# A change to a kernel

A Trainium2 kernel in raw Bass. Each change is traced through the code before it is run; then its result is given, and at the end why.

## The inputs

From the reference program:

~~~python
D_MODEL = 2048
BATCH = 1
SEQ = 256
DEPTH = 2
PLE_DIM = 256
N_BRANCH = 3
BRANCH_W = D_MODEL // 2
W_A = BRANCH_W
S5_GROUP = 16
S5_GROUPS = W_A // S5_GROUP
S5_STATE = 64
S5_DT_MIN = 0.001
S5_DT_MAX = 0.1
W_B = BRANCH_W
HY_ORDER = 2
HY_EMB = 33
HY_FF = 64
HY_DECAY_TARGET = 0.01
HY_FAST_DECAY = 0.3
HY_SLOW_DECAY = 1.5
MLA_HEADS = BRANCH_W // 128
MLA_NOPE = 128
MLA_ROPE = 64
MLA_V = 128
MLA_Q_LORA = D_MODEL // 4
MLA_KV_LORA = D_MODEL // 4
W_C = MLA_HEADS * MLA_V
ROPE_BASE = 10000.0
Q_BLOCK = 128
LN_EPS = 1e-5
RMS_EPS = 1e-6
DEEPNORM_ALPHA = (2 * DEPTH) ** 0.25
DEEPNORM_BETA = (8 * DEPTH) ** -0.25
SPLIT_SIZES = (W_A, W_A, 3 * W_B, W_B, MLA_Q_LORA, MLA_KV_LORA, MLA_ROPE, W_C,
               N_BRANCH * D_MODEL, D_MODEL)
N_IN = sum(SPLIT_SIZES)
kernel_name = "hybrid_s5_hyena_mla_deepnorm_encoder"
~~~

The reference program's inputs, by name, type and shape:

~~~text
x: float32 [1, 256, 2048]
p: float32 [2, 1, 256, 256]
positions: int32 [1, 256]
w_in: float32 [2, 2048, 16448]
s5_lambda_re: float32 [2, 2, 64, 64]
s5_lambda_im: float32 [2, 2, 64, 64]
s5_log_dt: float32 [2, 2, 64]
s5_b_re: float32 [2, 2, 64, 64, 16]
s5_b_im: float32 [2, 2, 64, 64, 16]
s5_c_re: float32 [2, 2, 64, 16, 64]
s5_c_im: float32 [2, 2, 64, 16, 64]
s5_d: float32 [2, 1024]
s5_w_glu: float32 [2, 1024, 1024]
s5_b_glu: float32 [2, 1024]
hy_conv_w: float32 [2, 3, 3072]
hy_conv_b: float32 [2, 3072]
hy_w1: float32 [2, 33, 64]
hy_b1: float32 [2, 64]
hy_w2: float32 [2, 64, 64]
hy_b2: float32 [2, 64]
hy_freq: float32 [2, 2, 64]
hy_w3: float32 [2, 64, 4096]
hy_b3: float32 [2, 4096]
hy_bias: float32 [2, 2, 1024]
mla_q_norm: float32 [2, 512]
mla_w_uq: float32 [2, 512, 1536]
mla_kv_norm: float32 [2, 512]
mla_w_ukv: float32 [2, 512, 2048]
w_lift: float32 [2, 3, 1024, 2048]
w_out: float32 [2, 2048, 2048]
w_ple: float32 [2, 256, 2048]
ln_g: float32 [2, 2048]
ln_b: float32 [2, 2048]
~~~

## The kernel

This version passes the check below. Parts that the changes do not touch are left out, as marked.

~~~python
import math
from contextlib import ExitStack
import numpy as np
import concourse.bass as bass
from concourse import mybir
F32 = mybir.dt.float32
F32R = mybir.dt.float32r
I32 = mybir.dt.int32
ALU = mybir.AluOpType
ACT = mybir.ActivationFunctionType
AX = mybir.AxisListType.X
P = 128
T = 256
D = 2048
# ... lines 15 to 17 left out
WT = W // P
# ... lines 19 to 21 left out
DIRS = 2
PAIRS = 4
COLS = WT * DIRS * PAIRS
CHUNKS = 4
CW = 512
STEP = 4
HOPS = T // STEP
SEG = HOPS + 2
# ... lines 30 to 67 left out
FILLS = {
# ... lines 69 to 73 left out
    "hyc":  [4, 4, 6, 4, 18, 18, 18, 18],
    "lift": [4, 4, 4, 4, 0, 0, 0, 0],
    "ple":  [5, 5, 8, 8, 2, 2, 2, 2],
# ... lines 77 to 83 stand in the diff
def nth(layer, stage, bank, n):
    before = sum(FILLS[s][bank] for s in STAGES[:STAGES.index(stage)])
    return layer * PER_LAYER[bank] + (before + 1) + n
def read_out(layer, stage, bank, n):
    return nth(layer, stage, bank, n) + 1
def columns(*parts):
    at, out = 0, {}
    for name, n in parts:
# ... lines 92 to 103 stand in the diff
    def did(self, ins):
        ins.then_inc(self.sem, 1)
        self.n += 1
    def wait(self, back=0):
        self.eng.wait_ge(self.sem, self.base + (self.n - back))
# ... lines 109 to 118 left out
def trunk(nc, x, blocks, lp, ln, bc, w1, w2, b3, decay, feats, pT, pos, angles, consts, out):
    with ExitStack() as ctx:
        def sb(name, cols, parts=P, dt=F32):
            return ctx.enter_context(nc.sbuf_tensor(name, [parts, cols], dt))
        def sem(name):
            return ctx.enter_context(nc.semaphore(name))
        XX = sb("XX", 2 * DT * T, dt=F32R)
        XH, XL = XX[:, 0:DT * T], XX[:, DT * T:2 * DT * T]
        ring = sb("ring", RING * HALF)
        WH, WL = sb("WH", BLK, dt=F32R), sb("WL", BLK, dt=F32R)
        CON = sb("CON", CP_N)
        PAR = sb("PAR", LP_N)
        LNP = sb("LNP", 2 * DT)
        ANG = sb("ANG", 2)
# ... lines 133 to 139 stand in the diff
        def area(at, n):
            return ARENA[:, at * T:(at + n) * T]
        def parts(name, at, n):
            return nc.alloc_sbuf_tensor_at(name, [P, n * T], F32R, offset=arena_at + at * T * 4)[:]
        def group(buf, i):
            return buf[:, i * 4 * T:(i + 1) * 4 * T]
        def split(ap, n):
            return ap.rearrange("p (n w) -> p n w", n=n)
        def con(name):
            return CON[:, CP[name][0]:CP[name][1]]
# ... lines 150 to 158 left out
        ident, ones, half_pi, token4 = con("ident"), con("ones"), ANG[:, 1:2], con("token4")
# ... lines 160 to 164 left out
        U4 = area(73, 8)
        T1, T2, V = area(65, 4), area(69, 4), area(81, 4)
        SP = area(85, 5)[:, 0:16 * SEG]
        TH, R4, RR = (area(85, 5)[:, 16 * SEG + i * COLS:16 * SEG + (i + 1) * COLS] for i in range(3))
        E, ET, F, M = area(90, 8), area(98, 4), area(102, 10), area(112, 2)
# ... lines 170 to 175 stand in the diff
        LRAW, GRAW = area(65, 3)[:, 0:640], area(68, 3)[:, 0:640]
        PA, PB = area(71, 1), area(72, 1)
        YAH, YAL, SIG = parts("YAH", 73, 8), parts("YAL", 81, 8), area(89, 8)
        SQ = area(121, 8)
        RS = area(113, 2)
        PR = area(71, 2)
# ... lines 182 to 208 left out
        def tiles(buf, at, n, w=T):
            return buf[:, at:at + n * w].rearrange("p (n w) -> p n w", w=w)
        bank = [ctx.enter_context(nc.psum_tensor(f"bank{b}", [P, CW], F32)) for b in range(8)]
        w_loaded = [sem(f"w_loaded{s}") for s in range(RING)]
        w_used = [sem(f"w_used{s}") for s in range(RING)]
        wh_ready = [sem(f"wh_ready{q}") for q in range(4)]
        parts_used = [sem(f"parts_used{q}") for q in range(4)]
        xh_ready, xl_ready = sem("xh_ready"), sem("xl_ready")
        yh_ready, yl_ready = sem("yh_ready"), sem("yl_ready")
        psum_full = [sem(f"psum_full{b}") for b in range(8)]
        psum_free = [sem(f"psum_free{b}") for b in range(8)]
        x_loaded = [sem(f"x_loaded{i}") for i in range(GROUPS)]
        consts_loaded, pos_loaded, params_loaded, bc_loaded = sem("consts_loaded"), sem("pos_loaded"), sem("params_loaded"), sem("bc_loaded")
        setup_step, zeroed, b3_free = sem("setup_step"), sem("zeroed"), sem("b3_free")
        late_loaded = sem("late_loaded")
        b3_loaded, b3_cleared = sem("b3_loaded"), sem("b3_cleared")
        dec_loaded, dec_free = sem("dec_loaded"), sem("dec_free")
        dve_step, act_step = sem("dve_step"), sem("act_step")
        rope_arg, rope_ready = sem("rope_arg"), sem("rope_ready")
# ... lines 228 to 234 stand in the diff
        gelu_ready, z_ready, glu_done = sem("gelu_ready"), sem("z_ready"), sem("glu_done")
        sq_ready, latent_ready, qk_ready = sem("sq_ready"), sem("latent_ready"), sem("qk_ready")
        max_ready, prob_ready = sem("max_ready"), sem("prob_ready")
        arg_ready, hid_ready = sem("arg_ready"), sem("hid_ready")
        taps_ready, abs_ready, ed_ready = sem("taps_ready"), sem("abs_ready"), sem("ed_ready")
        sums_ready = sem("sums_ready")
        z_in, yf_ready, yb_ready = sem("z_in"), sem("yf_ready"), sem("yb_ready")
        direct_ready = sem("direct_ready")
        mix_ready, mixh_ready, ples_ready = sem("mix_ready"), sem("mixh_ready"), sem("ples_ready")
        root_ready = sem("root_ready")
        var_ready, res_ready = sem("var_ready"), sem("res_ready")
        stored = sem("stored")
        u_scratch = nc.dram_tensor("u_scratch", (DEPTH, WT, P, T), F32).ap()
        y_scratch = nc.dram_tensor("y_scratch", (WT, P, T), F32).ap()
        block = ctx.enter_context(nc.Block())
        def load_number(layer, block_, turn=0, per=0):
# ... lines 251 to 253 left out
        def split_number(layer, block_, turn=0, per=0):
# ... lines 255 to 269 left out
        def make_wh(act, half, layer, *which):
            act.wait_ge(w_loaded[slot(which[0], half)], load_number(layer, *which) * 16)
            for q in (2 * half, 2 * half + 1):
                act.wait_ge(parts_used[q], split_number(layer, *which))
                nc.scalar.activation(wh[q], raw(which[0], q), ACT.Copy).then_inc(wh_ready[q], 1)
        def make_wl_quarter(q, layer, *which):
            nc.vector.wait_ge(wh_ready[q], split_number(layer, *which))
            nc.vector.tensor_tensor(wl[q], raw(which[0], q), wh[q].bitcast(F32),
                                    ALU.subtract).then_inc(w_used[slot(which[0], q // 2)], 1)
        def make_wl(eng, vec, layer, *which, halves=(0, 1)):
            for half in halves:
                for q in (2 * half, 2 * half + 1):
                    eng.wait_ge(wh_ready[q], split_number(layer, *which))
                    vec.tensor_tensor(wl[q], raw(which[0], q), wh[q].bitcast(F32),
                                      ALU.subtract).then_inc(w_used[slot(which[0], half)], 1)
        @block.sync
        def _(sp):
            flat = blocks.rearrange("l b h p n -> (l b h) p n")
            for s in (0, 1):
                sp.dma_start(slots[s], flat[s]).then_inc(w_loaded[s], 16)
            for i in range(GROUPS):
                sp.dma_start(group(RES, i), group(x, i)).then_inc(x_loaded[i], 16)
            for s in (2, 3):
                sp.dma_start(slots[s], flat[s]).then_inc(w_loaded[s], 16)
            with sp.Fori(1, DEPTH * HALVES // RING) as turn:
                for s in range(RING):
                    sp.wait_ge(w_used[s], turn * 2)
                    sp.dma_start(slots[s], flat[turn * RING + s]).then_inc(w_loaded[s], 16)
            for s in range(2):
                sp.wait_ge(w_used[s], DEPTH * HALVES // RING * 2)
                sp.dma_start(slots[s], flat[s]).then_inc(w_loaded[s], 16)
            for i in range(GROUPS):
                for b in (2 * i, 2 * i + 1):
                    sp.wait_ge(psum_free[b], read_out(DEPTH - 1, "out", b, 1))
# ... lines 304 to 306 left out
        def _(pool):
# ... lines 308 to 310 left out
            pool.dma_start(PAR[:], lp[0]).then_inc(params_loaded, 16)
            pool.wait_ge(x_loaded[GROUPS - 1], 16)
            pool.dma_start(CON[:], consts).then_inc(consts_loaded, 16)
            pool.sem_inc(y4_free, 1)
            with pool.Fori(0, DEPTH) as layer:
# ... lines 316 to 318 left out
                pool.dma_start(area(49, 16), bc[layer]).then_inc(bc_loaded, 16)
                for m in range(WT):
                    pool.wait_ge(psum_free[m % 2], read_out(layer, "ax", m % 2, m // 2))
# ... lines 322 to 324 left out
                    by_step = u_scratch[layer, m].rearrange("(q g) (t c) -> t g q c", q=PAIRS, t=STEP)
                    for t in range(STEP):
                        pool.dma_start(split(U4[32 * t:32 * t + 32, m * T:(m + 1) * T], PAIRS), by_step[t]).then_inc(u4_loaded, 16)
                with pool.Fori(0, WT) as ct:
                    pool.wait_ge(psum_free[7], read_out(layer, "s5", 7, ct))
# ... lines 330 to 338 stand in the diff
                pool.dma_start(FE[0:33, :], feats).then_inc(late_loaded, 16)
                for c in range(CHUNKS):
                    if c:
                        pool.wait_ge(psum_free[7], read_out(layer, "hyc", 7, hyc((c - 1) // 2, "taps", (c - 1) % 2, 7)))
# ... lines 343 to 347 left out
                    if c == 0:
                        pool.wait_ge(psum_full[5], nth(layer, "mla", 5, 8))
                    elif c == 2:
                        pool.wait_ge(psum_free[7], read_out(layer, "hyc", 7, hyc(0, "inv", 1, 7)))
# ... lines 352 to 355 left out
                pool.dma_start(PAR[:], lp[layer + 1]).then_inc(params_loaded, 16)
                pool.dma_start(PTI, pT[layer]).then_inc(late_loaded, 16)
                pool.wait_ge(late_loaded, layer * 64 + 64)
        def round_phase(dve, st, src, k, r, last=None):
            v = nc.vector
            st.did(v.tensor_scalar(k, src, INV_2PI, MAGIC, ALU.mult, ALU.add)); st.wait()
            st.did(v.tensor_scalar(k, k, -MAGIC, None, ALU.add)); st.wait()
            st.did(v.scalar_tensor_tensor(out=r, in0=k, scalar=-PI_1, in1=src, op0=ALU.mult, op1=ALU.add)); st.wait()
# ... lines 364 to 371 left out
        def _(dve):
            v = nc.vector
            S = [SP0[:, i * COLS:(i + 1) * COLS] for i in range(12)]
            lre, lim, ldt = (PAR[:, LP[name][0]:LP[name][1]] for name in ("lam_re", "lam_im", "log_dt"))
            def step_sizes(sa):
                k, r, e, dt = S[0], S[1], S[2], S[3]
                sa.did(v.tensor_scalar(k, ldt, 1 / math.log(2), MAGIC, ALU.mult, ALU.add)); sa.wait()
                sa.did(v.tensor_scalar(k, k, -MAGIC, None, ALU.add)); sa.wait()
                sa.did(v.scalar_tensor_tensor(out=r, in0=k, scalar=-LN2_1, in1=ldt, op0=ALU.mult, op1=ALU.add)); sa.wait()
# ... lines 381 to 394 left out
            def step_angles(sa):
                dt, a, th = S[3], S[5], S[6]
                sa.did(v.tensor_tensor(a, lre, dt, ALU.mult)); sa.wait()
                sa.did(v.tensor_tensor(S[7], lim, dt, ALU.mult)); sa.wait()
# ... lines 399 to 413 left out
            for i in range(GROUPS):
                dve.wait_ge(xh_ready, i + 1)
                v.tensor_tensor(group(XL, i), group(RES, i), group(XH, i).bitcast(F32), ALU.subtract).then_inc(xl_ready, 1)
# ... lines 417 to 421 left out
            with dve.Fori(0, DEPTH) as layer:
                st = Steps(dve, dve_step, layer, DVE_STEPS)
                full = lambda b, s, n: dve.wait_ge(psum_full[b], nth(layer, s, b, n))
                out_of = lambda b, s, n: dve.wait_ge(psum_free[b], read_out(layer, s, b, n))
                free = lambda ins, b: ins.then_inc(psum_free[b], 1)
# ... lines 427 to 453 left out
                st.did(v.tensor_tensor(S[4], lre, lre, ALU.mult)); st.wait()
                st.did(v.tensor_tensor(S[5], lim, lim, ALU.mult)); st.wait()
# ... lines 456 to 460 left out
                st.did(v.tensor_tensor(S[6], S[2], lim, ALU.mult)); st.wait()
# ... lines 462 to 464 left out
                st.did(v.tensor_tensor(S[7], S[0], lim, ALU.mult)); st.wait()
                st.did(v.tensor_tensor(S[6], S[6], S[7], ALU.subtract)); st.wait()
# ... lines 467 to 478 left out
                st.did(v.tensor_tensor(lr[2], PA[:, 0:COLS], PB[:, 0:COLS], ALU.subtract)); st.wait()
# ... lines 480 to 483 left out
                def product(a, b, o, n, minus, plus):
# ... lines 485 to 488 left out
                    st.did(v.tensor_tensor(o_r, pa, pb, ALU.subtract)); st.wait()
# ... lines 490 to 501 left out
                for r in range(2):
                    for d in range(2):
                        for raw_, tab, n in ((LRAW, LE, 4), (GRAW, GT, 5)):
                            src = raw_[:, r * 5 * COLS:(r * 5 + n) * COLS].rearrange("p (k c d q) -> p d c q k", k=n, d=2, q=PAIRS)[:, d]
                            dst = tab.rearrange("p (c r d q k) -> p r d c q k", r=2, d=2, q=PAIRS, k=n)[:, r, d]
                            if (d == 0) == (n == 4):
                                src = src[:, :, :, ::-1]
# ... lines 509 to 522 left out
                with dve.Fori(0, WT) as ct:
                    st.enter(ct, DVE_S5_STEPS)
                    def add_block(j):
                        tile_ = PROJ[:, bass.ds(ct * (8 * T) + j * T, T)]
                        dve.wait_ge(moved, layer * (9 * WT) + (ct * WT + (j + WT + 1)))
                        free(v.tensor_tensor(tile_, tile_, bank[j % 2][:, 0:T], ALU.add), j % 2)
# ... lines 529 to 544 left out
                    wl_for(0, 1)
                    st.did(v.tensor_tensor(terms(half(T2, 1), 4), bi, l_r, ALU.mult))
                    wl_for(0, 2)
# ... lines 548 to 553 stand in the diff
                    st.wait()
                    for g in range(2):
                        v.tensor_tensor(own(E, 1, g), flat(half(T2, 0), g), flat(half(T2, 1), g), ALU.add).then_inc(e_ready, 1)
                    wl_for(0, 3)
                    turns = TH[:, bass.ds(ct * 8, 8)].unsqueeze(2).to_broadcast([P, 8, HOPS])
                    hops = token4.unsqueeze(1).to_broadcast([P, 8, HOPS])
                    dve.wait_ge(e_ready, layer * (4 * WT) + (ct * 4 + 4))
# ... lines 561 to 565 left out
                    add_block(0)
                    st.wait()
                    v.tensor_tensor(half(CS, 1), half(T2, 1), half(T2, 0), ALU.subtract).then_inc(frac_ready, 1)
                    st.did(v.tensor_tensor(terms(T1, 5), cr, g_r, ALU.mult))
                    dve.wait_ge(frac_ready, layer * WT + (ct + 1))
                    wl_for(1, 2)
# ... lines 572 to 577 stand in the diff
                        if g:
                            st.wait()
                        wl_for(2, g)
                    st.did(v.tensor_tensor(terms(T1, 5), cr, g_i, ALU.mult))
                    wl_for(2, 2)
                    add_block(1)
                    st.did(v.tensor_tensor(terms(T2, 5), ci, g_r, ALU.mult))
                    wl_for(2, 3)
                    st.wait()
                    for g in range(2):
                        v.scalar_tensor_tensor(out=own(F, 1, g), in0=flat(ft[0], g), scalar=-1.0, in1=flat(ft[1], g),
                                               op0=ALU.mult, op1=ALU.subtract).then_inc(f_ready, 1)
                        wl_for(3, g)
                    wl_for(3, 2)
                    add_block(2)
                    wl_for(3, 3)
# ... lines 594 to 596 left out
                    full(2, "s5", ct)
                    st.did(v.tensor_tensor(half(T1, 0), cos_, bank[2][:, :], ALU.mult))
                    wl_for(4, 0)
                    free(v.tensor_tensor(half(T1, 1), sin_, bank[2][:, :], ALU.mult), 2)
                    wl_for(4, 1)
                    add_block(3)
                    full(3, "s5", ct)
                    st.did(v.tensor_tensor(half(T2, 0), cos_, bank[3][:, :], ALU.mult))
                    wl_for(4, 2)
# ... lines 606 to 612 stand in the diff
                    out_of(2, "s5", ct)
                    st.did(v.tensor_tensor(half(V, 1), half(T2, 0), half(T1, 1), ALU.subtract))
                    wl_for(5, 1)
                    add_block(4)
                    two = lambda b: b.rearrange("p (r c) -> p r c", r=2)
                    st.wait()
                    for d in range(2):
                        way = slice(None) if d == 0 else slice(None, None, -1)
                        seg = slice(d * T, (d + 1) * T)
# ... lines 622 to 634 stand in the diff
                    v.tensor_tensor(state(0), by_seg(half(V, 0)), by_seg(half(T2, 1)), ALU.subtract).then_inc(s_ready, 1)
                    wl_for(6, 2)
                    v.tensor_tensor(state(1), by_seg(half(T2, 0)), by_seg(half(V, 1)), ALU.add).then_inc(s_ready, 1)
                    wl_for(6, 3)
# ... lines 639 to 654 stand in the diff
                    free(v.tensor_scalar(rs, bank[4 + i][:, 0:T], 1 / 512, 1e-6, ALU.mult, ALU.add), 4 + i)
                    out_of(4 + i, "mla", 0)
# ... lines 657 to 670 left out
                def rotate(x1, x2, n, o1, o2, t1, t2):
# ... lines 672 to 674 left out
                    st.did(v.tensor_tensor(o1, t1, t2, ALU.subtract)); st.wait()
# ... lines 676 to 686 left out
                v.tensor_tensor(YAL, U, YAH.bitcast(F32), ALU.subtract).then_inc(yl_ready, 1)
# ... lines 688 to 767 left out
                def even_odd(o, c):
# ... lines 769 to 774 left out
                    v.tensor_tensor(ED[:, 2 * CW:4 * CW], b, f, ALU.subtract).then_inc(ed_ready, 1)
# ... lines 776 to 943 left out
                def low_part(i):
                    dve.wait_ge(xh_ready, layer * GROUPS + (GROUPS + i + 1))
                    v.tensor_tensor(group(XL, i), group(RES, i), group(XH, i).bitcast(F32), ALU.subtract).then_inc(xl_ready, 1)
# ... lines 947 to 980 left out
        def _(act):
# ... lines 982 to 988 left out
            for i in range(GROUPS):
                act.wait_ge(x_loaded[i], 16)
                a.activation(group(XH, i), group(RES, i), ACT.Copy).then_inc(xh_ready, 1)
            with act.Fori(0, DEPTH) as layer:
                st = Steps(act, act_step, layer, ACT_STEPS)
                full = lambda b, s, n: act.wait_ge(psum_full[b], nth(layer, s, b, n))
                out_of = lambda b, s, n: act.wait_ge(psum_free[b], read_out(layer, s, b, n))
                free = lambda ins, b: ins.then_inc(psum_free[b], 1)
# ... lines 997 to 1003 left out
                for m in range(WT):
# ... lines 1005 to 1009 left out
                    a.activation(by_step, bank[m % 2][:, T:2 * T].rearrange("p (c t) -> p t c", t=STEP), ACT.Copy).then_inc(moved, 1)
                    if m == 1:
                        act.wait_ge(consts_loaded, 16)
                    if 1 <= m < 5:
                        clear = (E[:, 0:4 * T], E[:, 4 * T:8 * T], F[:, 0:5 * T], F[:, 5 * T:10 * T])[m - 1]
                        a.activation(clear, CON[:, 0:clear.shape[1]], ACT.Copy, scale=0.0).then_inc(zeroed, 1)
                act.wait_ge(tanh_ready, layer * 3 + 3)
                with act.Fori(0, WT) as ct:
                    st.enter(ct, ACT_S5_STEPS)
                    def evict(j):
                        full(j % 2, "s5", ct * 4 + j // 2)
                        a.activation(PROJ[:, bass.ds(ct * (8 * T) + j * T, T)], bank[j % 2][:, T:2 * T], ACT.Copy).then_inc(moved, 1)
                    def turned(q):
                        b = 4 + q % 2
                        full(b, "s5", ct * (3, 2)[q % 2] + q // 2)
                        free(a.activation(ET[:, q % 2 * CW:(q % 2 + 1) * CW], bank[b][:, :], ACT.Copy), b)
# ... lines 1026 to 1032 stand in the diff
                    split_high(0)
                    evict(0)
# ... lines 1035 to 1040 stand in the diff
                    act.wait_ge(frac_ready, layer * WT + (ct + 1))
                    cos_, sin_ = CS[:, 0:CW], CS[:, CW:2 * CW]
                    st.did(a.activation(cos_, sin_, ACT.Abs))
# ... lines 1044 to 1050 left out
                    a.activation(rts[:, PAIRS:8, 0:HOPS - 1], rate(PAIRS), ACT.Copy).then_inc(phase_ready, 1)
# ... lines 1052 to 1061 left out
                    for q in range(PAIRS):
                        for t in range(STEP):
                            ins = window(q, t)
                        if q < 2:
                            make_wh(act, q, layer, B_S5 + 7, ct, 8)
                    free(ins, 4)
# ... lines 1068 to 1080 stand in the diff
                    out_of(4 + i, "mla", 0)
                    a.activation(ROOTS[2 * i], RS[:, i * T:(i + 1) * T], ACT.Sqrt).then_inc(root_ready, 1)
                def silu(i):
# ... lines 1084 to 1097 left out
                a.activation(YAH, U, ACT.Copy).then_inc(yh_ready, 1)
# ... lines 1099 to 1107 left out
                for h in range(HEADS):
# ... lines 1109 to 1115 left out
                    for b in range(2):
# ... lines 1117 to 1122 left out
                        for t in range(2):
                            full(t, "lifta", h // 2)
                            act.wait_ge(psum_free[2 + t], nth(layer, "lifta", 2 + t, h // 2))
# ... lines 1126 to 1130 left out
                def yb_high(half):
                    part = slice(half * 4 * T, (half + 1) * 4 * T)
                    act.wait_ge(yb_ready, layer * 2 + (half + 1))
                    a.activation(YBH[:, part], BC[:, part], ACT.Copy).then_inc(yh_ready, 1)
                for k in range(24):
                    o, s_ = k // 12, k % 12
                    make_wh(act, 0, layer, B_LIFT + 24 + k + 1)
                    if k == 0:
                        out_of(7, "mla", 7)
                        full(3, "lifta", 3)
                        a.activation(YCH, YC, ACT.Copy).then_inc(yh_ready, 1)
# ... lines 1142 to 1156 left out
                    if k % 6 == 3:
                        g = k // 6
                        for t in range(2):
# ... lines 1160 to 1162 left out
                            else:
                                act.wait_ge(psum_free[2 + t], nth(layer, "hyc", 2 + t, g))
                            free(a.activation(GA[:, t, :], bank[t][:, :], ACT.Sigmoid), t)
                    if s_ == 9:
                        full(7, "hyc", hyc(o, "fwd", 1, 7))
                        act.wait_ge(z_in, layer * ZIN + (26 if o else 24))
                        for m in range(8):
                            a.activation(HH[:, m * T:(m + 1) * T], BC[:, m * T:(m + 1) * T], ACT.Copy, scale=par("hy_bias", o * 8 + m)).then_inc(direct_ready, 1)
# ... lines 1171 to 1183 left out
                for m in range(10):
# ... lines 1185 to 1188 left out
                    if m in mix_pairs:
                        for n in mix_pairs[m]:
                            full(4 + n % 4, "ple", n // 4)
                            a.activation(MIXH[:, n * CW:(n + 1) * CW], bank[4 + n % 4][:, :], ACT.Copy).then_inc(mixh_ready, 1)
# ... lines 1193 to 1208 left out
                for g in range(GROUPS):
# ... lines 1210 to 1217 left out
                    a.activation(group(XH, g), group(RES, g), ACT.Copy).then_inc(xh_ready, 1)
                st.end()
        @block.tensor
        def _(pe):
            mm = nc.tensor.matmul
            for b in range(8):
                pe.sem_inc(psum_free[b], 1)
            for q in range(4):
                pe.sem_inc(parts_used[q], 1)
            with pe.Fori(0, DEPTH) as layer:
                def take_bank(b, stage, n):
                    pe.wait_ge(psum_free[b], nth(layer, stage, b, n))
                def out_of(b, stage, n):
                    pe.wait_ge(psum_free[b], read_out(layer, stage, b, n))
                def done(ins, b):
                    ins.then_inc(psum_full[b], 1)
                pending = []
                def release(ins):
                    if pending:
                        ins.then_inc(*pending.pop(0))
# ... lines 1238 to 1319 left out
                def wide_block(b, *which):
                    wide_half(b, 0, *which)
                    done(wide_half(b, 1, *which), b)
                for m in range(WT):
                    take_bank(m % 2, "ax", m // 2)
                    wide_block(m % 2, B_AX + m)
                settle()
# ... lines 1327 to 1333 stand in the diff
                    def turn(q):
                        b = 4 + q % 2
                        if q == 0:
                            pe.wait_ge(e_ready, layer * (4 * WT) + (ct * 4 + 4))
                        take_bank(b, "s5", ct * (3, 2)[q % 2] + q // 2)
                        for i in range(4):
                            ins = nc.tensor.transpose(bank[b][:, i * P:(i + 1) * P], part_of(E, i % 2, i // 2, q, P), ident)
                            if i < 3:
                                release(ins)
# ... lines 1343 to 1360 stand in the diff
                        for d in range(2):
                            at, first = (1 - d) * 96, (STEP - 1) * (1 - d) * 32
                            for r in range(2):
# ... lines 1364 to 1385 stand in the diff
                    block_at(0)
                    block_at(1)
# ... lines 1388 to 1411 left out
                for k in range(WT):
                    w = unsplit(B_GLU + k // 2)
                    pe.wait_ge(gelu_ready, layer * WT + (k + 1))
                    for m in range(WT):
                        if k == 0 and m % 2 == 0:
                            take_bank(m // 2, "glu", 0)
                        at = (k % 2 * WT + m) * P
# ... lines 1419 to 1493 left out
                def taps(o, c):
# ... lines 1495 to 1499 left out
                    for q in (0, 2, 1, 3):
                        d, t = q // 2, q % 2
                        rows = slice(64 * d, 64 * d + 64)
# ... lines 1503 to 1584 left out
                for m in range(10):
                    take_bank(m % 2, "ple", m // 2)
                    whole_block(m % 2, xh, xl, B_PLE + m)
                    if m in (1, 4):
                        pe.wait_ge(mix_ready, layer * 16 + 16)
                        for n in range(4 * (m // 4), 4 * (m // 4) + 4):
                            b = 4 + n % 4
                            take_bank(b, "ple", n // 4)
                            for i in range(4):
                                at = i % 2 * D + (2 * n + i // 2) * P
# ... lines 1595 to 1645 left out
                for g in range(GROUPS):
                    for b in (2 * g, 2 * g + 1):
                        take_bank(b, "out", 1)
                    for m in range(4 * g, 4 * g + 4):
                        b = 2 * g + m // 2 % 2
                        for t in range(2):
                            at = (m % 2 * 2 + t) * P
# ... lines 1653 to 1656 left out
    return np.concatenate(tiles_, axis=1)
# ... lines 1658 to 1698 left out
def feature_tiles(a):
    return np.ascontiguousarray(np.moveaxis(a.reshape(-1, P), 1, 0))
def shape_constants():
    con = np.zeros((P, CP_N), np.float32)
    def put(name, a):
        con[:, CP[name][0]:CP[name][1]] = a
# ... lines 1705 to 1707 left out
    order = np.concatenate([np.arange(P), 255 - np.arange(P)])
    by_parity = np.concatenate([np.arange(0, T, 2), np.arange(1, T, 2)])
    put("cos", fold(np.cos(ang)[:, order]))
    put("sin", fold(np.sin(ang)[:, order]))
    put("icos", np.cos(ang.T)[:P, by_parity] / T)
    put("isin", -np.sin(ang.T)[:P, by_parity] / T)
# ... lines 1714 to 1719 stand in the diff
    n_ch = 2 * W
    tl = np.linspace(0.0, 1.0, T, dtype=np.float32)[:, None]
# ... lines 1722 to 1728 left out
def kernel(x, p, positions, w_in, s5_lambda_re, s5_lambda_im, s5_log_dt, s5_b_re, s5_b_im, s5_c_re, s5_c_im,
# ... lines 1730 to 1732 left out
    from concourse.bass_utils import run_bass_kernel_spmd
    def tile_rows(a):
# ... lines 1735 to 1742 stand in the diff
        conv_b=hy_conv_b, w1=hy_w1, b1=hy_b1, w2=hy_w2, b2=hy_b2, freq=hy_freq, w3=hy_w3, b3=hy_b3, bias=hy_bias,
        q_norm=mla_q_norm, w_uq=mla_w_uq, kv_norm=mla_kv_norm, w_ukv=mla_w_ukv, w_lift=w_lift, w_out=w_out,
        w_ple=w_ple, ln_g=ln_g, ln_b=ln_b).items()}
    i = arrays
    con, angles, feats, decay = shape_constants()
    blocks, lp, ln, bc, b3 = [], [], [], [], []
    for l in range(DEPTH):
        blocks.append(weight_blocks(i["w_in"][l], i["w_glu"][l], i["w_uq"][l], i["w_ukv"][l], i["w3"][l],
                                    i["w_lift"][l], i["w_ple"][l], i["w_out"][l]))
# ... lines 1752 to 1758 stand in the diff
        ln.append(np.concatenate([feature_tiles(i[k][l]) for k in ("ln_g", "ln_b")], axis=1))
        b = np.stack([i["b_re"][l], i["b_im"][l]]).reshape(2, DIRS, WT, PAIRS, 2, STATE, 16)
        c = np.stack([i["c_re"][l], i["c_im"][l]]).reshape(2, DIRS, WT, PAIRS, 2, 16, STATE)
        both = np.stack([b.transpose(4, 5, 2, 0, 1, 3, 6), c.transpose(4, 6, 2, 0, 1, 3, 5)], axis=3)
        bc.append(both.reshape(P, -1))
        b3.append(i["b3"][l].reshape(2, CHUNKS, CW).transpose(1, 0, 2))
# ... lines 1765 to 1783 left out
~~~

## The check

Each version is built for the chip and then run in the instruction-level simulator with its race detector on. The run must end, and the outputs must be finite and agree with the reference within bounds. A version can fail by a data race, a semaphore race, a deadlock, NaN or inf, wrong values, a read of memory that it has not written, or a refusal by the build. The simulator fills memory that was never written with NaN and refuses most reads of bytes that still belong to an earlier tile. The race detector takes semaphore waits and drains, with what follows from them, as order. Queue order serves between TensorE's matmuls and transposes, except in the row-tile case below; on another engine it does not order a compute instruction's write after an earlier compute instruction's read, whatever the distance. It also counts as data races, when nothing orders them, two engines on one PSUM bank and 32-partition quadrant, reads included; two matmuls from different row tiles of one tiling mode into one bank and quadrant; and two Pool instructions in which different Q7 cores both read or both write the same 16 partitions, the cores being counted from each operand's start partition. A wait on an engine's compute instruction covers its earlier compute instructions. Most reads of SBUF or PSUM bytes last written under another tensor's name are refused, padding included.

## Change 1, to the kernel above

~~~diff
--- before.py
+++ after.py
@@ -77,7 +77,7 @@
     "out":  [2, 2, 2, 2, 2, 2, 2, 2],
 }
 ZIN = 24 + 2
-DVE_STEPS, DVE_S5_STEPS = 437, 23
+DVE_STEPS, DVE_S5_STEPS = 429, 22
 SETUP_STEPS = 31
 ACT_STEPS, ACT_S5_STEPS = 8, 1
 PER_LAYER = [sum(FILLS[s][b] for s in STAGES) for b in range(8)]
@@ -92,12 +92,12 @@
         out[name] = (at, at + n)
         at += n
     return out, at
-LP, LP_N = columns(("lam_re", COLS), ("lam_im", COLS), ("log_dt", COLS), ("d4", WT * PAIRS), ("b_glu", WT),
+LP, LP_N = columns(("lam_re", COLS), ("lam_im", COLS), ("log_dt", COLS), ("d", WT), ("b_glu", WT),
                    ("conv_w0", 24), ("conv_w1", 24), ("conv_w2", 24), ("conv_b", 24), ("hy_bias", 16),
                    ("q_norm", 4), ("kv_norm", 4),
                    ("b1", 1), ("b2", 1), ("freq0", 1), ("freq1", 1))
 CP, CP_N = columns(("cos", 2 * T), ("sin", 2 * T), ("icos", T), ("isin", T), ("token4", HOPS),
-                   ("ident", P), ("ones", P))
+                   ("ident", P), ("ones", P), ("eye4", 32))
 class Steps:
     def __init__(self, eng, sem, layer, per_layer, first=0):
         self.eng, self.sem, self.base, self.n, self.per = eng, sem, layer * per_layer + first, 0, per_layer
@@ -133,7 +133,7 @@
         ROPE = sb("ROPE", 2 * T)
         NS = sb("NS", 16)[:]
         SM = sb("SM", 8)
-        sb("pad", 24)
+        sb("pad", 16)
         arena_at = nc.sbuf_base
         assert arena_at % 128 == 0, arena_at
         ARENA = nc.alloc_sbuf_tensor_at("ARENA", [P, 130 * T + T // 2], F32, offset=arena_at)
@@ -170,6 +170,7 @@
         CS, RT = area(116, 4), area(120, 2)
         LE, GT = area(122, 2), area(124, 3)[:, 0:COLS * 10]
         BK = ARENA[:, 126 * T + T // 2:130 * T + T // 2]
+        UC, DIAG = area(127, 1), area(128, 1)[:, 0:32]
         Y4 = area(0, 1)
         UP = [(ET if m < 4 else BK)[:, m % 4 * T:(m % 4 + 1) * T] for m in range(WT)]
         SP0 = area(25, 3)
@@ -228,7 +229,8 @@
         half_angles, tanh_ready = sem("half_angles"), sem("tanh_ready")
         us_written, us_landed, u4_loaded = sem("us_written"), sem("us_landed"), sem("u4_loaded")
         moved = sem("moved")
-        e_ready = sem("e_ready")
+        e_ready, diag_ready = sem("e_ready"), sem("diag_ready")
+        uc_ready = sem("uc_ready")
         frac_ready, phase_ready = sem("frac_ready"), sem("phase_ready")
         f_ready, m_ready, s_ready = sem("f_ready"), sem("m_ready"), sem("s_ready")
         ys_written, y4_free, y_loaded = sem("ys_written"), sem("y4_free"), sem("y_loaded")
@@ -330,9 +332,11 @@
                     pool.dma_start(y_scratch[ct], Y4).then_inc(ys_written, 16)
                     pool.wait_ge(ys_written, layer * (16 * WT) + (ct * 16 + 16))
                     pool.sem_inc(y4_free, 1)
-                    by_pair = y_scratch[ct].rearrange("(t g) (q c) -> q g t c", t=STEP, q=PAIRS)
+                    by_group = y_scratch[ct].rearrange("(g t h) (q c) -> q g h t c", g=2, t=STEP, q=PAIRS)
                     for q in range(PAIRS):
-                        pool.dma_start(split(U4[32 * q:32 * q + 32, bass.ds(ct * T, T)], STEP), by_pair[q]).then_inc(y_loaded, 16)
+                        for g_ in range(2):
+                            rows = slice(32 * q + 16 * g_, 32 * q + 16 * g_ + 16)
+                            pool.dma_start(split(U4[rows, bass.ds(ct * T, T)], STEP), by_group[q, g_]).then_inc(y_loaded, 16)
                 pool.wait_ge(yl_ready, layer * 4 + 1)
                 pool.dma_start(W1[0:33, :], w1[layer]).then_inc(late_loaded, 16)
                 pool.dma_start(W2[0:64, :], w2[layer]).then_inc(late_loaded, 16)
@@ -548,6 +552,8 @@
                     rows = [slice(64 * g, 64 * g + 64) for g in range(2)]
                     own = lambda buf, r, g: buf.rearrange("p (r n g h) -> p r n g h", r=2, g=2, h=16)[rows[g], r, :, g, :]
                     flat = lambda buf, g: buf[rows[g], :].rearrange("p (n h) -> p n h", h=16)
+                    dve.wait_ge(psum_free[4], nth(layer, "s5", 4, ct * 3))
+                    v.tensor_tensor(DIAG, con("eye4"), PAR[:, bass.ds(ct + LP["d"][0], 1)].to_broadcast([P, 32]), ALU.mult).then_inc(diag_ready, 1)
                     st.wait(2)
                     for g in range(2):
                         v.tensor_tensor(own(E, 0, g), flat(half(T1, 0), g), flat(half(T1, 1), g), ALU.subtract).then_inc(e_ready, 1)
@@ -572,6 +578,7 @@
                     st.did(v.tensor_tensor(terms(T2, 5), ci, g_i, ALU.mult))
                     wl_for(1, 3)
                     ft = [b[:, 0:40 * 16] for b in (T1, T2)]
+                    dve.wait_ge(psum_free[7], nth(layer, "s5", 7, ct))
                     for g in range(2):
                         st.wait(g)
                         st.did(v.tensor_tensor(own(F, 0, g), flat(ft[0], g), flat(ft[1], g), ALU.subtract))
@@ -606,7 +613,6 @@
                     free(v.tensor_tensor(half(T2, 1), sin_, bank[3][:, :], ALU.mult), 3)
                     wl_for(4, 3)
                     out_of(3, "s5", ct)
-                    dve.wait_ge(psum_free[7], nth(layer, "s5", 7, ct))
                     st.wait()
                     st.did(v.tensor_tensor(half(V, 0), half(T1, 0), half(T2, 1), ALU.add))
                     wl_for(5, 0)
@@ -622,13 +628,13 @@
                         for r in range(2):
                             st.did(v.tensor_tensor_scan(two(T1)[:, r, seg][:, way], RT[:, seg][:, way], two(V)[:, r, seg][:, way], 0.0, ALU.mult, ALU.add))
                         wl_for(5, 2 + d)
+                    add_block(5)
                     cosb, sinb = (b.unsqueeze(1).to_broadcast([P, 2, CW]) for b in (cos_, sin_))
                     st.wait()
                     st.did(v.tensor_tensor(two(V), cosb, two(T1), ALU.mult))
                     wl_for(6, 0)
                     st.did(v.tensor_tensor(two(T2), sinb, two(T1), ALU.mult))
                     wl_for(6, 1)
-                    add_block(5)
                     st.wait()
                     state = lambda r: segs[:, r * 8:(r + 1) * 8, 1:HOPS + 1]
                     by_seg = lambda b: b.rearrange("p (n c) -> p n c", n=8)
@@ -639,16 +645,12 @@
                     dve.wait_ge(s_ready, layer * (2 * WT) + (ct * 2 + 2))
                     wl_for(7, 0)
                     add_block(6)
-                    st.did(v.tensor_tensor(split(V[:, 0:T], PAIRS), split(U4[:, bass.ds(ct * T, T)], PAIRS),
-                                           PAR[:, bass.ds(ct * PAIRS + LP["d4"][0], PAIRS)].unsqueeze(2).to_broadcast([P, PAIRS, HOPS]), ALU.mult))
                     for q in range(1, 4):
                         wl_for(7, q)
-                    dve.wait_ge(y4_free, layer * WT + (ct + 1))
                     add_block(7)
                     st.wait()
-                    full(7, "s5", ct)
-                    free(v.tensor_tensor(Y4, V[:, 0:T], bank[7][:, 0:T], ALU.add), 7)
                     st.leave(WT)
+                out_of(7, "s5", WT - 1)
                 for i in range(2):
                     rs = RS[:, i * T:(i + 1) * T]
                     full(4 + i, "mla", 0)
@@ -1026,7 +1028,8 @@
                     def window(q, t):
                         rows = slice(32 * t, 32 * t + 32)
                         src = bank[4][32 * q:32 * q + 32, (3 - t) * 32:(7 - t) * 32]
-                        return a.activation(M[rows, q * P:(q + 1) * P], src, ACT.Copy)
+                        by_group = lambda b, order: b.rearrange(order, t=STEP, g=2)
+                        return a.activation(by_group(M[rows, q * P:(q + 1) * P], "p (g t h) -> p t g h"), by_group(src, "p (t g h) -> p t g h"), ACT.Copy)
                     def split_high(j):
                         for half in range(2):
                             make_wh(act, half, layer, B_S5 + j + 1, ct, 8)
@@ -1035,6 +1038,8 @@
                     split_high(1)
                     evict(1)
                     act.wait_ge(us_landed, layer * WT + WT)
+                    act.wait_ge(u4_loaded, layer * (64 * WT) + (ct * 64 + 64))
+                    a.activation(UC, U4[:, bass.ds(ct * T, T)], ACT.Copy).then_inc(uc_ready, 1)
                     turned(0)
                     turned(1)
                     make_wh(act, 0, layer, B_S5 + 3, ct, 8)
@@ -1068,13 +1073,16 @@
                     evict(6)
                     split_high(7)
                     evict(7)
+                    act.wait_ge(y4_free, layer * WT + (ct + 1))
+                    full(7, "s5", ct)
+                    free(a.activation(Y4, bank[7][:, 0:T], ACT.Copy), 7)
                     st.leave(WT)
                 for b in (0, 1):
                     out_of(b, "s5", 31)
                 a.activation(SQ, PROJ[:, 24 * T:32 * T], ACT.Square).then_inc(sq_ready, 1)
                 act.wait_ge(s_ready, layer * (2 * WT) + 2 * WT)
                 for ct in range(WT):
-                    act.wait_ge(y_loaded, layer * (64 * WT) + 64 * (ct + 1))
+                    act.wait_ge(y_loaded, layer * (128 * WT) + 128 * (ct + 1))
                     a.activation(Ut[:, ct, :].rearrange("p (c t) -> p c t", t=STEP),
                                  U4[:, ct * T:(ct + 1) * T].rearrange("p (t c) -> p c t", t=STEP), ACT.Gelu_apprx_tanh).then_inc(gelu_ready, 1)
                 for i in range(2):
@@ -1327,7 +1335,7 @@
                 pe.wait_ge(consts_loaded, 16)
                 with pe.Fori(0, WT) as ct:
                     part_of = lambda buf, r, d, q, w: buf[:, (r * 8 + d * PAIRS + q) * w:(r * 8 + d * PAIRS + q + 1) * w]
-                    u4 = lambda q: U4[:, bass.ds(ct * T + q * HOPS, HOPS)]
+                    uc = lambda q: UC[:, q * HOPS:(q + 1) * HOPS]
                     def block_at(j):
                         take_bank(j % 2, "s5", ct * 4 + j // 2)
                         wide_block(j % 2, B_S5 + j, ct, 8)
@@ -1343,18 +1351,20 @@
                         done(ins, b)
                     def inputs(q):
                         if q == 0:
-                            pe.wait_ge(u4_loaded, layer * (64 * WT) + (ct * 64 + 64))
+                            pe.wait_ge(uc_ready, layer * WT + (ct + 1))
                             take_bank(2, "s5", ct)
                             take_bank(3, "s5", ct)
                         out_of(4 + q % 2, "s5", ct * (3, 2)[q % 2] + q // 2)
                         for i in range(4):
                             d, r = i // 2, i % 2
-                            o = bank[2 + r][:, (d * PAIRS + q) * HOPS:(d * PAIRS + q + 1) * HOPS]
-                            ins = mm(o, ET[:, q % 2 * CW + i * P:q % 2 * CW + (i + 1) * P], u4(q), start=True, stop=True)
-                            if q == PAIRS - 1 and d == 1:
-                                done(ins, 2 + r)
-                            else:
-                                release(ins)
+                            for g in range(2):
+                                o = bank[2 + r][64 * g:64 * g + 64, (d * PAIRS + q) * HOPS:(d * PAIRS + q + 1) * HOPS]
+                                at = q % 2 * CW + i * P + 64 * g
+                                ins = mm(o, ET[:, at:at + 64], uc(q), start=True, stop=True)
+                                if q == PAIRS - 1 and d == g == 1:
+                                    done(ins, 2 + r)
+                                else:
+                                    release(ins)
                     def lags():
                         pe.wait_ge(f_ready, layer * (2 * WT) + (ct * 2 + 2))
                         take_bank(4, "s5", ct * 3 + 2)
@@ -1364,22 +1374,25 @@
                                 for q in range(PAIRS):
                                     w_ = part_of(E, r, d, q, P)[:, first:first + 32]
                                     f = part_of(F, r, d, q, 160)[:, d * 32:d * 32 + P]
-                                    ins = mm(bank[4][32 * q:32 * q + 32, at:at + P], w_, f, start=(d == r == 0), stop=(d == r == 1), skip_group_check=True)
-                                    if not d == r == 1 or q < PAIRS - 1:
-                                        release(ins)
+                                    release(mm(bank[4][32 * q:32 * q + 32, at:at + P], w_, f, start=(d == r == 0), stop=False, skip_group_check=True))
+                        pe.wait_ge(diag_ready, layer * WT + (ct + 1))
+                        for q in range(PAIRS):
+                            ins = mm(bank[4][32 * q:32 * q + 32, 96:P], ident[:, 32 * q:32 * q + 32], DIAG, start=False, stop=True, skip_group_check=True)
                         done(ins, 4)
                     def outputs():
                         pe.wait_ge(s_ready, layer * (2 * WT) + (ct * 2 + 2))
                         out_of(4, "s5", ct * 3 + 2)
                         take_bank(7, "s5", ct)
                         for q in range(PAIRS):
-                            o = bank[7][:, q * HOPS:(q + 1) * HOPS]
-                            release(mm(o, M[:, q * P:(q + 1) * P], u4(q), start=True, stop=False))
+                            o = [bank[7][64 * g:64 * g + 64, q * HOPS:(q + 1) * HOPS] for g in range(2)]
+                            for g in range(2):
+                                release(mm(o[g], M[:, q * P + 64 * g:q * P + 64 * g + 64], uc(q), start=True, stop=False))
                             for d in range(2):
                                 for r in range(2):
-                                    f = part_of(F, r, d, q, 160)[:, (1 - d) * 32:(1 - d) * 32 + P]
+                                    f = part_of(F, r, d, q, 160)[:, (1 - d) * 32:(1 - d) * 32 + P].rearrange("p (t g h) -> p g t h", t=STEP, g=2)
                                     x_ = part_of(SP, r, d, q, SEG)[:, 2 * d:2 * d + HOPS]
-                                    ins = mm(o, f, x_, start=False, stop=(d == 1 and r == 1))
+                                    for g in range(2):
+                                        ins = mm(o[g], f[:, g], x_, start=False, stop=(d == 1 and r == 1))
                         done(ins, 7)
                     for b in (0, 1):
                         out_of(b, "ax", 3)
@@ -1714,6 +1727,7 @@
     put("token4", STEP * np.arange(HOPS))
     put("ident", np.eye(P))
     put("ones", 1.0)
+    put("eye4", np.tile(np.eye(32), (PAIRS, 1)))
     half = 32
     inv = np.float32(10000.0) ** (-np.arange(half, dtype=np.float32) / np.float32(half))
     angles = np.stack([np.tile(inv, 4), np.full(P, HALF_PI, np.float32)], axis=1).astype(np.float32)
@@ -1735,8 +1749,6 @@
         return np.ascontiguousarray(np.moveaxis(a.reshape(T, -1, P), (2, 1), (0, 1)).reshape(P, -1))
     def states(a):
         return a.reshape(DIRS, WT, PAIRS, 2, STATE).transpose(3, 4, 1, 0, 2).reshape(P, COLS)
-    def pair_rows(a):
-        return np.tile(a.reshape(WT * PAIRS, 2 * 16).T, (STEP, 1))
     arrays = {k: np.asarray(v) for k, v in dict(
         x=x, p=p, positions=positions, w_in=w_in, lre=s5_lambda_re, lim=s5_lambda_im, ldt=s5_log_dt, b_re=s5_b_re,
         b_im=s5_b_im, c_re=s5_c_re, c_im=s5_c_im, d=s5_d, w_glu=s5_w_glu, b_glu=s5_b_glu, conv_w=hy_conv_w,
@@ -1752,7 +1764,7 @@
         twice = lambda a: np.tile(a, 2)[:, None]
         ldt = np.broadcast_to(i["ldt"][l][:, :, None], (DIRS, W // 16, STATE))
         lp.append(np.concatenate(
-            [states(i["lre"][l]), states(i["lim"][l]), states(ldt), pair_rows(i["d"][l]), feature_tiles(i["b_glu"][l])]
+            [states(i["lre"][l]), states(i["lim"][l]), states(ldt), feature_tiles(i["d"][l]), feature_tiles(i["b_glu"][l])]
             + [feature_tiles(i["conv_w"][l, k]) for k in range(3)]
             + [feature_tiles(i[k][l]) for k in ("conv_b", "bias", "q_norm", "kv_norm")]
             + [twice(i["b1"][l]), twice(i["b2"][l]), twice(i["freq"][l, 0]), twice(i["freq"][l, 1])], axis=1))
~~~

### Trace

1. The hunks, in order.
- Constants: `DVE_STEPS` 437→429, `DVE_S5_STEPS` 23→22.
- Columns: `d4` (32) becomes `d` (8); `CP` gains `eye4` (32).
- `pad` 24→16.
- New `UC` = area(127,1) and `DIAG` = area(128,1)[:, 0:32].
- New semaphores `diag_ready` and `uc_ready`.
- Pool: eight y DMAs per ct instead of four.
- DVE: writes `DIAG` behind a psum_free[4] wait; the psum_free[7] wait moves up; `add_block(5)` moves up; the d4 multiply and the Y4 add go; `out_of(7)` follows the loop.
- ACT: `window` permutes columns; `UC` copy; Y4 copy from bank 7; y_loaded target 128.
- PE: `uc` operands, 64-column matmuls into banks 2, 3 and 7, four DIAG matmuls into bank 4.
- Host: `eye4` and `feature_tiles(d)`; `pair_rows` goes.

2. Space and steps. LP shrinks by 24 columns, CP grows by 32, pad shrinks by 8: the net is zero, so `arena_at` keeps its value. One `st.did` per ct is removed, eight per layer: 437−8=429 and 23−1=22. The DIAG write is not a `did`, so `st.wait(2)` still names the same products. The arithmetic agrees.

3. Skip term. `ident[:, 32q:32q+32]` against `DIAG` gives out[i,j] = d[32q+i] when i=j. Columns 96:128 are the zero-lag block: `window` takes source block 3−t+t', which is 3 when t=t'. The flags: d=r=0 starts on columns 96:224 and clears the quadrant's bits for the bank; d=1 writes columns 0:128, overwriting 0:96 and adding on 96:128; DIAG, with start=False, adds there too. PAR column ct+LP["d"] on partition p holds feature 128ct+p, which matches row 32q+16g+h. The values are right.

4. Layout. `window` writes M columns as (g t h), so `M[:, q*P+64g:+64]` is group g. `f[:, g]` is [P,4,16], 64 columns in (t h) order, the same order. Bank 7 rows are g*64+t*16+h, and `"(g t h) (q c) -> q g h t c"` takes them to U4 rows 32q+16g+h, columns (t c), which Gelu reads as `(t c)`. Outputs start at partition 0 or 64, legal column tiles. All contract 128 rows, so no two row tiles meet in a bank. In bank 7 each q starts both groups, then accumulates; the next q's start clears bits only after q is complete.

5. Pool counts. 2×4 DMAs of 16 give 128 per ct; ACT waits `128*WT*layer + 128*(ct+1)`. The y DMAs overwrite U4[ct] after psum_free[7], incremented by ACT's Y4 copy, and that wait covers ACT's earlier UC read. y4_free: the initial 1 lets ct=0 through; ct=1 needs 2, which Pool gives after the first store lands. No cycle.

6. The removed DVE `full(7)`. It ordered the next trip's writes of E, F and SP behind the PE. E: last read by `lags`, and `psum_free[4] >= nth(ct*3)` needs all three frees of ct−1, the last from `window` after `done(ins, 4)`. F and SP: the moved psum_free[7] wait stands before the first F write and so before `state`. M, ET and UC are written by ACT, which waits full(7, ct−1). After the loop `out_of(7, "s5", WT - 1)` covers RS over M. At ct=7 ACT has waited full(7) before SQ (121..129) overwrites UC and DIAG. Each has its line.

7. `add_block(5)` earlier: can it deadlock? It needs evict(5), hence PE block 5, hence wl quarters 0..3 of split 4. `wl_for(4, 3)`, the last of them, is made before `add_block(4)`. The exact PE and ACT order is in left-out lines; nothing printed makes block 5 need split 6 or `s_ready`.

8. First UC write. UC is columns 127T..128T; BK is 126.5T..130.5T. UP[4] = 126.5T..127.5T and UP[5] = 127.5T..128.5T lie under it. Is their store to `u_scratch` finished? ACT has `act.wait_ge(us_landed, layer * WT + WT)` directly before the UC copy, the wait that also protects ET over UP[0..3]. UC is covered, and `u4_loaded` covers its source.

9. First DIAG write. DIAG is columns 128T..128T+32, inside UP[5]. UP[5] carries the m=5 tile of the "ax" stage, which Pool sends to `u_scratch` after `psum_free[m % 2]` (the DMA line itself is left out; the names `us_written`, `us_landed` and the aliasing of ET with UP fit). What holds DVE at ct=0, layer 0?
 - `psum_free[4] >= nth(0,"s5",4,0)`: "ax" takes only banks 0 and 1 (`m % 2`), so this is 1, already given by `pe.sem_inc(psum_free[b], 1)`. It says nothing of Pool.
 - `wl_for(0,1)` and `wl_for(0,2)` wait wh_ready of split 0, made by ACT in `split_high(0)`. That follows ACT's m loop, so ACT's writes of UP and its consts_loaded wait are ordered, and `eye4` is readable.
 - ACT's us_landed wait stands after `split_high(1)` and `evict(1)`, so split 0 does not carry it.
 - PE's first wait that depends on u4 is in `inputs`, after `turn(0)`, which needs e_ready, incremented after DIAG on DVE.
 - The weight ring runs on the sync queue; bc_loaded's DMA is issued before the m loop.
 So no printed line orders DVE's write after the DMA's read of UP[5].

10. Could earlier code supply the order? In the version before, DVE's setup tables end at GT, 124T+640 columns = 126.5T exactly, where BK begins, and DVE's other s5 buffers lie outside UP. Lines 509–522 and 529–544 are left out and may hold a wait; none shown on DVE names us_landed or u4_loaded. A DMA read is ordered by its completion semaphore, as the Trainium skill's DMA page states, so DVE being many instructions later gives no order. The same exposure returns at layer 1.

11. Weighing. Arithmetic, counts, bank flags and layouts hold. The one open access is DIAG's first write in each layer over UP[5], while Pool's store may still read it; UC has the us_landed wait, DIAG has not. The forecast is a data race between the vector engine and that DMA, with the reservation that left-out vector lines could contain the missing wait.

Verdict before the run: it fails with a data race (chance of passing: 36 in 100).

### Result

The version was refused by the build.

~~~text
AssertionError: matmul: the stationary operand (lhsT) lowers to [[33408, 128], [32, 4], [1, 16]], which must be a [K, M] pattern with exactly one free dimension (got 3 dims including the partition dim); slice or rearrange lhsT so its free dims merge (the compiler back end: "RHS AP can only have one free dimension")
  line 1792, in kernel: trunk(nc, **args)
  line 1228, in trunk: @block.tensor
  line 1416, in _: outputs()
  line 1395, in outputs: ins = mm(o[g], f[:, g], x_, start=False, stop=(d == 1 and r == 1))
~~~

## Trying a fix

The message says that a stationary operand may have only one free dimension. `f[:, g]` in `outputs` has two, `[32, 4], [1, 16]`: the change's `"p (t g h) -> p g t h"` view picks one 16-wide group out of each 32-wide block of F, so the 64 columns lie apart. The leading `[33408, 128]` is the partition dimension. M and ET slices are contiguous and keep the rule.

A repair can put each group's columns together in F: 5 blocks of 16, 80 columns per group. Both F writers and the moving operand in `lags` then have to use that order, and in this patch bank 4's lag columns and `window` use it too; this keeps the 64-column matmuls, which a return to 128 columns would undo. Step 9's open access gets its `us_landed` wait too, since no printed vector line supplies it.

~~~diff
--- before.py
+++ after.py
@@ -551,6 +551,7 @@
                     wl_for(0, 2)
                     rows = [slice(64 * g, 64 * g + 64) for g in range(2)]
-                    own = lambda buf, r, g: buf.rearrange("p (r n g h) -> p r n g h", r=2, g=2, h=16)[rows[g], r, :, g, :]
-                    flat = lambda buf, g: buf[rows[g], :].rearrange("p (n h) -> p n h", h=16)
+                    own = lambda buf, r, g, w=16: buf.rearrange("p (r n g h) -> p r n g h", r=2, g=2, h=w)[rows[g], r, :, g, :]
+                    flat = lambda buf, g, w=16: buf[rows[g], :].rearrange("p (n h) -> p n h", h=w)
+                    dve.wait_ge(us_landed, layer * WT + WT)
                     dve.wait_ge(psum_free[4], nth(layer, "s5", 4, ct * 3))
                     v.tensor_tensor(DIAG, con("eye4"), PAR[:, bass.ds(ct + LP["d"][0], 1)].to_broadcast([P, 32]), ALU.mult).then_inc(diag_ready, 1)
@@ -582,5 +583,5 @@
                     for g in range(2):
                         st.wait(g)
-                        st.did(v.tensor_tensor(own(F, 0, g), flat(ft[0], g), flat(ft[1], g), ALU.subtract))
+                        st.did(v.tensor_tensor(own(F, 0, g, 80), flat(ft[0], g, 80), flat(ft[1], g, 80), ALU.subtract))
                         if g:
                             st.wait()
@@ -593,5 +594,5 @@
                     st.wait()
                     for g in range(2):
-                        v.scalar_tensor_tensor(out=own(F, 1, g), in0=flat(ft[0], g), scalar=-1.0, in1=flat(ft[1], g),
+                        v.scalar_tensor_tensor(out=own(F, 1, g, 80), in0=flat(ft[0], g, 80), scalar=-1.0, in1=flat(ft[1], g, 80),
                                                op0=ALU.mult, op1=ALU.subtract).then_inc(f_ready, 1)
                         wl_for(3, g)
@@ -1028,7 +1029,6 @@
                     def window(q, t):
                         rows = slice(32 * t, 32 * t + 32)
-                        src = bank[4][32 * q:32 * q + 32, (3 - t) * 32:(7 - t) * 32]
-                        by_group = lambda b, order: b.rearrange(order, t=STEP, g=2)
-                        return a.activation(by_group(M[rows, q * P:(q + 1) * P], "p (g t h) -> p t g h"), by_group(src, "p (t g h) -> p t g h"), ACT.Copy)
+                        src = split(bank[4][32 * q:32 * q + 32, 0:224], 2)[:, :, (3 - t) * 16:(7 - t) * 16]
+                        return a.activation(split(M[rows, q * P:(q + 1) * P], 2), src, ACT.Copy)
                     def split_high(j):
                         for half in range(2):
@@ -1370,13 +1370,15 @@
                         take_bank(4, "s5", ct * 3 + 2)
                         for d in range(2):
-                            at, first = (1 - d) * 96, (STEP - 1) * (1 - d) * 32
+                            at, first = (1 - d) * 48, (STEP - 1) * (1 - d) * 32
                             for r in range(2):
                                 for q in range(PAIRS):
                                     w_ = part_of(E, r, d, q, P)[:, first:first + 32]
-                                    f = part_of(F, r, d, q, 160)[:, d * 32:d * 32 + P]
-                                    release(mm(bank[4][32 * q:32 * q + 32, at:at + P], w_, f, start=(d == r == 0), stop=False, skip_group_check=True))
+                                    f = split(part_of(F, r, d, q, 160), 2)[:, :, d * 16:d * 16 + 64]
+                                    o = split(bank[4][32 * q:32 * q + 32, 0:224], 2)[:, :, at:at + 64]
+                                    release(mm(o, w_, f, start=(d == r == 0), stop=False, skip_group_check=True))
                         pe.wait_ge(diag_ready, layer * WT + (ct + 1))
                         for q in range(PAIRS):
-                            ins = mm(bank[4][32 * q:32 * q + 32, 96:P], ident[:, 32 * q:32 * q + 32], DIAG, start=False, stop=True, skip_group_check=True)
+                            o = split(bank[4][32 * q:32 * q + 32, 0:224], 2)[:, :, 48:64]
+                            ins = mm(o, ident[:, 32 * q:32 * q + 32], split(DIAG, 2), start=False, stop=True, skip_group_check=True)
                         done(ins, 4)
                     def outputs():
@@ -1390,5 +1392,5 @@
                             for d in range(2):
                                 for r in range(2):
-                                    f = part_of(F, r, d, q, 160)[:, (1 - d) * 32:(1 - d) * 32 + P].rearrange("p (t g h) -> p g t h", t=STEP, g=2)
+                                    f = split(part_of(F, r, d, q, 160), 2)[:, :, (1 - d) * 16:(1 - d) * 16 + 64]
                                     x_ = part_of(SP, r, d, q, SEG)[:, 2 * d:2 * d + HOPS]
                                     for g in range(2):
~~~

Each group's stationary window is now 64 adjacent columns, one free dimension. The sizes agree: 2 × 80 = 160 in F, 2 × 7 × 16 = 224 in bank 4, with the zero lag at 48:64 of each group, and no tile or step count changes. The new risks are the two-dimensional moving operand and PSUM output in `lags`, a use of F in left-out lines, and the early `add_block(5)`. The `us_landed` wait is one ACT already makes, so a cycle is unlikely. Chance of passing: 73 in 100.

The patched version passed the check.

The passing run confirms the cure in the simulator; the patched version was not run on a chip. The regrouping of F cures the refused operand and keeps the 64-column matmuls. It gives up the (t g h) order of F and of the lag columns in bank 4. The `us_landed` wait rests on left-out lines and no run tested it alone, so it may be more order than needed. No other printed place needs mending.

## Why change 1 failed

The rule that decides is the one in the build's message: a stationary operand has exactly one free dimension, so its free dims must merge. Two dims with counts above 1 merge only where the outer step equals the inner count times the inner step. Before the change `outputs` passed the contiguous 128-column slice of F itself, which met the rule.

On a chip. The build refuses this version, so no program exists and nothing reaches a chip.

The trace in hindsight. Step 4 went wrong. It took `f[:, g]` as "[P,4,16], 64 columns in (t h) order" and checked the order, the start partitions, the row tiles and the start flags, as if any view of 64 columns could serve as lhsT. It wrote down the shape and did not ask whether its dims merge. ACT's `window` reorders M so that a group's slice is contiguous; F had no such reordering.

Step 9's race on DIAG was never reported. The build stopped before any run of the failing version, and the patched version carries an added `us_landed` wait, so its pass does not tell whether left-out lines already gave that order. The suspicion stays open. Step 11's "layouts hold" carried the error of step 4 forward, and the forecast named a race where the result was a refusal by the build.

To carry over. When a change splits a matmul's stationary operand by a rearrange and an index, write out the step and count of each remaining free dim and check that they merge into one; here a step of 32 over runs of 16 did not.
